# A change to a kernel

A Trainium2 kernel in Tile. Each change is traced through the code before it is run; then its result is given, and at the end why.

## The inputs

From the reference program:

~~~python
D_MODEL = 1024
BATCH = 1
SEQ = 1024
DEPTH = 1
GDN_HEADS = 4
GDN_HEAD_DIM = 128
GDN_WIDTH = GDN_HEADS * GDN_HEAD_DIM
GDN_CONV = 4
GDN_CHUNK = 64
DIL_HEADS = 8
DIL_HEAD_DIM = 64
DIL_WIDTH = DIL_HEADS * DIL_HEAD_DIM
DIL_PATTERNS = ((128, 1), (512, 4), (2048, 16))
BAND_BLOCK = 128
MIX_WIDTH = GDN_WIDTH + DIL_WIDTH
IN_COLS = 3 * GDN_WIDTH + GDN_WIDTH + 2 * GDN_HEADS + 3 * DIL_WIDTH
D_FF = 2816
FFN_CONV = 3
EPS = 1e-6
kernel_name = "hymba_gdn_dilated_convffn"
_drawn_inputs = setup_inputs
def setup_inputs(seed: int = 0) -> dict:
    key = jax.random.key(seed)
    ks = jax.random.split(key, 14)
    f32 = jnp.float32
    x = jax.random.normal(ks[0], (BATCH, SEQ, D_MODEL), f32)
    norm1_w = 1.0 + 0.02 * jax.random.normal(ks[1], (DEPTH, D_MODEL), f32)
    w_in = jax.random.normal(ks[2], (DEPTH, D_MODEL, IN_COLS), f32) * D_MODEL ** -0.5
    conv_qkv_w = jax.random.normal(ks[3], (DEPTH, GDN_CONV, 3 * GDN_WIDTH), f32) * GDN_CONV ** -0.5
    a_log = jnp.log(jax.random.uniform(ks[4], (DEPTH, GDN_HEADS), f32, 1.0, 16.0))
    dt = jnp.exp(jax.random.uniform(ks[5], (DEPTH, GDN_HEADS), f32, math.log(1e-3), math.log(1e-1)))
    dt_bias = dt + jnp.log(-jnp.expm1(-dt))
    gdn_norm_w = 1.0 + 0.02 * jax.random.normal(ks[6], (DEPTH, GDN_HEAD_DIM), f32)
    w_out = jax.random.normal(ks[7], (DEPTH, MIX_WIDTH, D_MODEL), f32) * MIX_WIDTH ** -0.5
    norm2_w = 1.0 + 0.02 * jax.random.normal(ks[8], (DEPTH, D_MODEL), f32)
    w_up = jax.random.normal(ks[9], (DEPTH, D_MODEL, 2 * D_FF), f32) * D_MODEL ** -0.5
    ffn_conv_w = jax.random.normal(ks[10], (DEPTH, FFN_CONV, 2 * D_FF), f32) * FFN_CONV ** -0.5
    w_down = jax.random.normal(ks[11], (DEPTH, D_FF, D_MODEL), f32) * D_FF ** -0.5
    final_norm_w = 1.0 + 0.02 * jax.random.normal(ks[12], (D_MODEL,), f32)
    return {"x": x, "norm1_w": norm1_w, "w_in": w_in, "conv_qkv_w": conv_qkv_w,
            "a_log": a_log, "dt_bias": dt_bias, "gdn_norm_w": gdn_norm_w, "w_out": w_out,
            "norm2_w": norm2_w, "w_up": w_up, "ffn_conv_w": ffn_conv_w, "w_down": w_down,
            "final_norm_w": final_norm_w}
def setup_inputs(seed=0):
    import zlib
    import numpy as np
    out = dict(_drawn_inputs(seed))
    spreads = {}
    factors = {'norm1_w': 3.633, 'gdn_norm_w': 6.476, 'norm2_w': 12.03, 'final_norm_w': 8.342}
    for name, (base, spread) in spreads.items():
        noise = np.random.default_rng([zlib.crc32(name.encode()), seed]).standard_normal(out[name].shape)
        drawn = base * np.exp(spread * noise) if base else spread * noise
        out[name] = __import__('jax').numpy.asarray(drawn.astype(out[name].dtype))
    for name, factor in factors.items():
        out[name] = (out[name] * factor).astype(out[name].dtype)
    return out
~~~

## The kernel

This version passes the check below. Parts that the changes do not touch are left out, as marked.

~~~python
import numpy as np
from contextlib import ExitStack
import concourse.bass as bass
import concourse.tile as tile
from concourse import mybir
F32 = mybir.dt.float32
F32R = mybir.dt.float32r
AF = mybir.ActivationFunctionType
OP = mybir.AluOpType
AX = mybir.AxisListType
PSUM = bass.MemoryType.PSUM
DRAM = bass.MemoryType.DRAM
P = 128
S = 1024
KT = 8
H = 4
NCH = 8
FT = 22
NEG = -1.0e30
APART = 0.5
KSLACK = 1.0
EPS = 1e-6
SLOTS = {"kT": 2, "kU": 2, "dv": 2, "dw": 2, "kt": 4, "uy": 5, "qa": 4, "ev": 2, "go": 2, "Xa": 7, "Xb": 9}
TURNS = {"kT*": ("kT", "kU"), "dv*": ("dv", "dw"), "X": ("Xa",) * 7 + ("Xb",) * 9}
HTAGS = ("kU", "kU", "dw", "dw", "kt", "kt", "kt", "kt", "uy", "uy", "uy", "uy", "uy", "qa", "qa", "qa", "qa",
         "ev", "ev", "go", "go") + ("Xa",) * 7
R1TAGS = ("kU", "kt", "qa", "uy", "kt", "qa", "uy", "ev", "kU", "dw", "uy")
R2TAGS = ("kt", "kt", "uy", "uy", "qa", "qa", "ev", "go", "go", "dw", "Xa")
PTAGS = ("Xb",) * 9 + ("Xa",) * 2
TOKEN = "pe"
SLACK = 3.0
HOP = 0.5
ASLACK = 1.2
MSLACK = 1.5
PSLACK = 0.5
TSLACK = 0.0, 0.0
URGENT = 400
MGAP = 0.6
DENSE = ([("k", 3), ("V", 0), ("V", 1)] + [(c, h) for h in range(4) for c in "qv"]
         + [("a", p, i) for p in range(4) for i in range(2)] + [("z", h) for h in range(4)])
class Weave:
    def __init__(self):
        self.pe = 0.0
        self.free = {}
        self.ready = {}
        self.made = {}
        self.used = {}
        self.rings = {}
        self.streams = []
        self.done = set()
    def add(self, level, gen):
        self.streams.append([self.pe, level, len(self.streams), gen])
    def slot(self, tile, tag, bufs):
        ring = self.rings.setdefault(tag, [])
        name = tile.tensor.name
        self.ready[name] = self.used.get(ring[-bufs], 0.0) if len(ring) >= bufs else 0.0
        ring.append(name)
        return tile
    def slot_free(self, tag, bufs):
        ring = self.rings.get(tag, [])
        return self.used.get(ring[-bufs], 0.0) - self.pe if len(ring) >= bufs else 0.0
    def account(self, engine, us, outs, ins, lag):
        names = [a.tensor.name for a in outs + ins]
        free = max(self.free.get(engine, 0.0), self.pe)
        t = max([free] + [d.get(n, 0.0) for n in names for d in (self.ready, self.made)]) + us
        self.free[engine] = free + us
        for n in names:
            self.used[n] = max(self.used.get(n, 0.0), t + lag)
        for a in outs:
            self.ready[a.tensor.name] = t + lag
    def product(self, us, out, *ins):
        names = [a.tensor.name for a in ins] + [out.tensor.name]
        self.pe = max([self.pe] + [self.ready.get(n, 0.0) for n in names]) + us
        for n in names:
            self.used[n] = max(self.used.get(n, 0.0), self.pe + 0.25)
        self.made[out.tensor.name] = self.pe + 0.25
    def need(self, *tiles, slack=0.0):
        return max([0.0] + [self.ready.get(t.tensor.name, 0.0) for t in tiles]) - self.pe + slack
    def until(self, name):
        while name not in self.done:
            yield 0.3
    def run(self):
        idle = 0
        while self.streams:
            ready = [s for s in self.streams if s[0] <= self.pe]
            if not ready:
                self.pe = min(s[0] for s in self.streams)
                idle += 1
                assert idle < 4000, [(s[3].__name__, s[0]) for s in self.streams]
                continue
            s = min(ready, key=lambda s: s[1:3])
            before = self.pe
            try:
# ... lines 94 to 98 left out
class Engine:
    def __init__(self, wv, eng, name, fixed, per, lag=0.28, first=None):
        self.args = wv, eng, name, fixed, per, lag, first
    def __getattr__(self, op):
        wv, eng, name, fixed, per, lag, first = self.args
        def call(*a, **kw):
            aps = [x for x in a + tuple(kw.values()) if hasattr(x, "tensor")]
            acc = [kw["accum_out"]] if "accum_out" in kw else []
            n = float(np.prod(aps[0].shape[1:]))
            us = 0.3 + 0.165 * n if kw.get("op") == OP.pow else fixed + per * n
            if acc:
                us += 0.3 if name == "scalar" else 0.085
            wv.account(name, us, aps[:1] + acc, aps[1:], lag)
            if first is None:
                return getattr(eng, op)(*a, **kw)
            with first(offset=URGENT):
                return getattr(eng, op)(*a, **kw)
        return call
def hybrid_layer(tc, I, out):
# ... lines 118 to 126 left out
    cp = es.enter_context(tc.tile_pool(name="cp", bufs=1))
    wp = es.enter_context(tc.tile_pool(name="wp", bufs=1))
    lp = es.enter_context(tc.tile_pool(name="lp", bufs=1))
    sp = es.enter_context(tc.tile_pool(name="sp", bufs=1))
    pp_ = es.enter_context(tc.tile_pool(name="pp", bufs=2, space=PSUM))
    dp = es.enter_context(tc.tile_pool(name="dp", bufs=1, space=DRAM))
    def tile_(pool, shape, dt, name, tag, bufs):
        return wv.slot(pool.tile(list(shape), dt, name=name, tag=tag, bufs=bufs), tag, bufs)
    turns = {}
    def A(name, tag, dt=F32, shape=(P, 1024)):
        if tag in TURNS:
            i = turns[tag] = turns.get(tag, -1) + 1
            tag = TURNS[tag][i % len(TURNS[tag])]
        return tile_(lp, shape, dt, name, tag, SLOTS[tag])
    def X(name, dt=F32R):
        return A(name, "X", dt)
    def const(name, shape, src=None):
        t = cp.tile(list(shape), F32, name=name)
        if src is not None:
            sy.dma_start(t, src)
        return t
    order = mybir.DependencyInfo(mybir.DependencyClass.NoSync, mybir.DependencyReason.DATA)
    def after(inst, anchor, reason="keeps a slot free until it is needed"):
        tc.add_manual_dep(inst.ins, anchor.ins.name, order, reason=reason)
    def mm(dst, lhs, rhs, us, start=True, stop=True, **kw):
        tc.stamp_issue_order_token(nc.tensor.matmul(dst, lhs, rhs, start=start, stop=stop, **kw).ins, TOKEN)
        wv.product(us, dst, lhs, rhs)
    def tp(dst, src):
        tc.stamp_issue_order_token(nc.tensor.transpose(dst, src, ident).ins, TOKEN)
        wv.product(0.11, dst, src)
    def mm3(dst, lhs, rhs, first, last, **kw):
        us = (rhs[0].shape[-1] + 32) / 2400
        mm(dst, lhs[0], rhs[0], us, first, False, **kw)
        mm(dst, lhs[0], rhs[1], us, False, False, **kw)
        mm(dst, lhs[1], rhs[0], us, False, last, **kw)
    def split(src, hi, lo):
        ac.activation(hi, src, AF.Copy)
        return ve.tensor_tensor(lo, src, hi.bitcast(F32), op=OP.subtract)
    def raw_weight(src, n=1024):
        st = tile_(wp, [P, n], F32, "wst", "wst", 2)
        sy.dma_start(st, src)
        return st
    def weight(src, n=1024, st=None):
        if st is None:
            st = raw_weight(src, n)
        hi = tile_(wp, [P, n], F32R, "whi", "whi", 2)
        lo = tile_(wp, [P, n], F32R, "wlo", "wlo", 2)
        split(st, hi, lo)
        return hi, lo
    def wk(src, st=None):
        return [t.rearrange("p (k m) -> p k m", k=KT) for t in weight(src, st=st)]
# ... lines 178 to 182 left out
    def rsqrt(dst, src, n):
        po_.tensor_tensor(dst, src, mhalf[:, :n], op=OP.pow)
    mixer = dp.tile([8, P, S], F32, name="mixer")
    mdram = dp.tile([H, 32, 1024], F32, name="mdram")
    gdram = dp.tile([NCH * H, P], F32, name="gdram")
    xdram = dp.tile([H, 32, 1024], F32, name="xdram")
    xtdram = dp.tile([H, 32, 1024], F32, name="xtdram")
    apark = dp.tile([4, 2, P, S], F32, name="apark")
    vpark = dp.tile([S, 512], F32, name="vpark")
    qpark = dp.tile([H, P, S], F32, name="qpark")
    atpark = dp.tile([H, P, S], F32, name="atpark")
    xpark = dp.tile([KT, P, S], F32, name="xpark")
    upark = dp.tile([FT, P, S], F32, name="upark")
    def bank(tag, name="ps"):
        return tile_(pp_, (P, 512), F32, name, tag, 2)
    def next_bank(tag, *tiles, slack=0.0):
        while max(wv.need(*tiles), wv.slot_free(tag, 2)) + slack > 1e-3:
            yield max(wv.need(*tiles), wv.slot_free(tag, 2)) + slack
        return bank(tag)
    def half(i):
        return slice(i * 512, i * 512 + 512)
    def v8(t):
        return t.rearrange("p (c t) -> p c t", c=NCH)
    warm = tile_(sp, [P, P], F32, "warm", "r1", 1)
    ve.memset(warm, 1.0)
    xs, xts = [], []
    acc = A("acc", "go")
    wk0 = []
    def split_x(xt, k, sl):
        hi, lo = xs[k]
        ac.activation(hi[:, sl], xt[:, sl], AF.Copy, scale=n1[:, k:k + 1])
        ve.scalar_tensor_tensor(lo[:, sl], xt[:, sl], n1[:, k:k + 1], hi[:, sl].bitcast(F32), op0=OP.mult,
                                op1=OP.subtract)
    for k in range(KT):
        xt = A("xt", ("kT*", "dv*")[k % 2])
        xts.append(xt)
        if k % 2 == 0:
            wst = tile_(wp, [P, 2, 384], F32, "wst", "wst", 2)
            whi, wlo = [A(nm, "uy", F32R, (P, 2, 384)) if k < 4 else A(nm, "kt", F32R, (P, 2, 384))
                        for nm in ("whi", "wlo")]
            wk0.append((whi, wlo))
        xs.append((X("xhi"), X("xlo")))
        if k == 0:
            sy.dma_start(wst[:, 0, :], I["w0"][0, :, 0])
# ... lines 227 to 233 left out
        else:
# ... lines 235 to 239 left out
            split_x(xt, k, slice(0, S))
        sq = A("sq", "qa")
        ac.activation(sq, xt, AF.Square)
        if k == 0:
# ... lines 244 to 267 left out
    ve.tensor_tensor(wba[:, :, :8], wba[:, :, :8], n1[:, :, None].to_broadcast([P, KT, 8]), op=OP.mult)
    barow = A("barow", "go")
    wbank = bank("atr", "warm")
    for _ in range(18):
        mm(wbank[:, :P], warm, warm, 0.3)
    pst = [bank(t) for t in ("hf", "asc", "ch") for _ in range(2)]
    def first():
        for k in range(KT):
            w = wk0[k // 2]
            for i in range(6) if k else (0, 2, 4, 1, 3, 5):
                yield wv.need(*xs[k], *w)
                m, h = divmod(i, 2)
                wm = [t[:, k % 2, m * P:(m + 1) * P] for t in w]
                mm3(pst[i], wm, [t[:, half(h)] for t in xs[k]], k == 0, k == KT - 1)
        wv.done.add("first")
# ... lines 283 to 285 left out
        yield wv.need(acc, slack=8.0)
# ... lines 287 to 304 left out
    beta = sp.tile([P, NCH, H], F32, name="beta")
    gc = sp.tile([P, NCH, H], F32, name="gc")
    ngam = sp.tile([P, NCH, H], F32, name="ngam")
    ngc = sp.tile([P, NCH, H], F32, name="ngc")
    def gates():
# ... lines 310 to 317 left out
        yield wv.need(barow, slack=2.0)
        pt = yield from next_bank("atr", barow)
# ... lines 320 to 324 left out
        ba = sp.tile([P, NCH, 8], F32, name="ba")
# ... lines 326 to 330 left out
        zt = sp.tile([P, NCH, H], F32, name="zt")
        ve.tensor_tensor(zt, ba[:, :, H:], dtb[:, None, :].to_broadcast([P, NCH, H]), op=OP.add)
        az = sp.tile([P, NCH, H], F32, name="az")
# ... lines 334 to 337 left out
        ea = sp.tile([P, H], F32, name="ea")
        ac.activation(ea, alog, AF.Exp)
        g = sp.tile([P, NCH, H], F32, name="g")
        ve.scalar_tensor_tensor(g, az, -1.0, ea[:, None, :].to_broadcast([P, NCH, H]), op0=OP.mult,
                                       op1=OP.mult)
        pt = yield from next_bank("atr", g)
# ... lines 344 to 353 left out
        wv.done.add("gates")
    def scaled(pair, name, by_class=False, tag="ev", t=None, hs=(0, 1)):
        if t is None:
            t = A(name, tag)
        for h in hs:
            sl = half(h)
            if by_class:
                ve.tensor_tensor(t[:, sl].rearrange("p (n c u) -> p n u c", n=4, c=4),
                                        pair[h].rearrange("p (n u c) -> p n u c", n=4, c=4),
                                        rstdB[:, sl].rearrange("p (n u c) -> p n u c", n=4, c=4), op=OP.mult)
            else:
                ve.tensor_tensor(t[:, sl], pair[h], rstdB[:, sl], op=OP.mult)
        return t
    klast = []
    kends = {}
    def conv_silu(xr, j, name, tag):
        y = A(name, tag)
        ac.activation(y, xr, AF.Copy, scale=gcw[:, j, 3:4])
        for d in (1, 2, 3):
            inst = ve.scalar_tensor_tensor(y[:, d:], xr[:, :S - d], gcw[:, j, 3 - d:4 - d], y[:, d:],
                                           op0=OP.mult, op1=OP.add)
            if j // 4 == 1 and d == 2 and klast:
                after(inst, klast[-1], "the keys before go first")
        if j // 4 != 1:
            ac.activation(y, y, AF.Silu)
            return y
        th = ac.activation(xr, y, AF.Tanh, scale=0.5)
        klast.append(ve.scalar_tensor_tensor(y, xr, 1.0, y, op0=OP.add, op1=OP.mult))
        kends[j - 4] = th, klast[-1]
        return y
    def silu2(xr, name):
        y = A(name, "ev")
        ac.activation(y, xr, AF.Tanh, scale=0.5)
        ve.scalar_tensor_tensor(y, y, 1.0, xr, op0=OP.add, op1=OP.mult)
        return y
    def small(name, bufs=2):
        return tile_(sp, (P, NCH), F32, name, name, bufs)
    G = [dict() for _ in range(H)]
    T = {}
    gated = {}
    def first_keys():
        xr = [scaled(pst[2 * h:2 * h + 2], "xr", tag=("ev", "ev", "qa")[h]) for h in range(3)]
        for h in range(3):
            T["k", h] = conv_silu(xr[h], 4 + h, "kT", "kT*")
            wv.add(3, kprep(h))
            yield wv.need(T["k", h])
    def dense():
# ... lines 401 to 403 left out
        srcs, tiles = [], 0
        for col in DENSE:
            if col[0] == "V":
                srcs += [I["wv"][j] for j in range(4)]
            else:
                srcs.append(I["wi"][tiles])
                tiles += 1
        place = [0]
        raw = [raw_weight(srcs[0])]
        nxt = [weight(None, st=raw.pop())]
        raw.append(raw_weight(srcs[1]))
        def take():
            w = nxt.pop()
            i = place[0] = place[0] + 1
            if i < len(srcs):
                nxt.append(weight(None, st=raw.pop()))
            if i + 1 < len(srcs):
                raw.append(raw_weight(srcs[i + 1]))
            return w
        def values_by_token(g):
# ... lines 424 to 432 left out
            for i in range(0, 4, 2):
                vx = A("vx", "ev", shape=(P, 2, 512))
                for e in range(2):
                    c = 4 * g + i + e
# ... lines 437 to 440 left out
        for i, col in enumerate(DENSE):
# ... lines 442 to 449 left out
            for hh in range(2):
                pt = bank("hf")
                yield wv.need(pt, *w)
                for k in range(KT):
                    mm3(pt, [t[:, k, :] for t in w], [t[:, half(hh)] for t in xs[k]], k == 0, k == KT - 1)
                    yield 0.0
                pair.append(pt)
                if hh == 0:
                    xr = A("aqkv" if kind == "a" else "xr", "go" if kind == "k" else "ev")
                scaled(pair, "xr", kind == "a", t=xr, hs=(hh,))
            if kind == "k":
                T["k", h] = conv_silu(xr, 4 + h, "kT", "kT*")
                wv.add(3, kprep(h))
            elif kind == "q":
                q = conv_silu(xr, h, "qT", "qa")
                wv.add(4, qprep(h, q))
            elif kind == "v":
                v = conv_silu(xr, 8 + h, "vT", "qa")
                wv.add(4, vprep(h, v))
            elif kind == "z":
                og = gated[h] = A("og", "kT*")
                sy.dma_start(og, mixer[h])
                ve.tensor_tensor(og, og, silu2(xr, "zz"), op=OP.mult)
# ... lines 473 to 476 left out
    def tokens(src, dst, scale=None, ss=None):
        for hh in range(2):
            pt = yield from next_bank("atr", src)
            for c in range(4):
                i = 4 * hh + c
                tp(pt[:, c * P:(c + 1) * P], src[:, i * P:(i + 1) * P])
            if dst is not None and scale is None:
                ua.activation(dst[:, half(hh)], pt, AF.Copy)
            for c in range(4):
                i = 4 * hh + c
                if scale is not None:
                    ua.activation(dst[:, i * P:(i + 1) * P], pt[:, c * P:(c + 1) * P], AF.Copy,
                                         scale=scale[:, i:i + 1])
                if ss is not None:
                    sq = tile_(sp, [P, P], F32, "sq", ("osq", "w2", "w3")[i % 3], 1)
                    ua.activation(sq, pt[:, c * P:(c + 1) * P], AF.Square, accum_out=ss[:, i:i + 1])
        return dst
    def kprep(h):
        d = G[h]
        kT = T["k", h]
        yield from wv.until("gates")
        yield wv.need(gc)
        dec = A("dec", ("dv", "dw")[h % 2])
        gend = small("gend")
        gel = small("gel")
# ... lines 502 to 514 left out
        ac.activation(ge, gel, AF.Exp)
        yield wv.need(kT, slack=SLACK + 1.5 * (h == 0))
        ssk = small("ssk")
        d["ktok"] = yield from tokens(kT, A("ktok", "kt"), None, ssk)
        ve.tensor_scalar(ssk, ssk, 4.0 * EPS, None, op0=OP.add)
        nk = small("nk", 4)
# ... lines 521 to 525 left out
        ve.tensor_tensor(ke, bp, eg, op=OP.mult)
        um = A("um", "uy", shape=(P, NCH, P))
        for c0 in range(0, NCH, 4):
            pt = yield from next_bank("atr", slack=KSLACK * (c0 == h == 0))
            for c in range(4):
                cs = slice((c0 + c) * P, (c0 + c + 1) * P)
                mm(pt[:, c * P:(c + 1) * P], kT[:, cs], kT[:, cs], 0.224)
            for c in range(4):
                i = c0 + c
# ... lines 535 to 537 left out
        for r in range(4):
            b = slice(32 * r, 32 * r + 32)
            sy.dma_start(md[r], um[b, :, b])
        d.update(kT=kT, dec=dec, ge=ge, nk=nk, bp=bp, ke=ke, um=um)
        wv.done.add(("k", h))
        if all(("k", i) in wv.done for i in range(H)):
            forward_sub()
    def qprep(h, qT):
        d = G[h]
        yield from wv.until(("k", h))
        yield wv.need(qT, slack=SLACK)
# ... lines 549 to 552 left out
        rsqrt(rq, ssq, NCH)
        at = A("at", "qa", shape=(P, NCH, P))
        for c0 in range(0, NCH, 4):
            pt = yield from next_bank("atr")
            for c in range(4):
                cs = slice((c0 + c) * P, (c0 + c + 1) * P)
                mm(pt[:, c * P:(c + 1) * P], d["kT"][:, cs], qT[:, cs], 0.224)
            for c in range(4):
                i = c0 + c
# ... lines 562 to 569 left out
    def vprep(h, vT):
        yield from wv.until(("q", h))
        yield wv.need(vT, slack=SLACK)
        G[h]["vtok"] = yield from tokens(vT, A("vtok", ("dv", "dw")[h % 2]), G[h]["nk"])
        wv.done.add(("v", h))
    def forward_sub():
        mt_t = A("mt", "go")
        sy.dma_start(mt_t, mdram.rearrange("h p f -> (h p) f"))
        mt = mt_t.rearrange("p (j i) -> p j i", j=32)
        xi_t = A("xi", "go")
        xi = xi_t.rearrange("p (i c) -> p i c", i=32)
        tmp = tile_(sp, [P, 256], F32, "tmp", "t1", 1)
# ... lines 582 to 598 left out
    def apart():
        while wv.pe < mlast[0] + MGAP:
            yield mlast[0] + MGAP - wv.pe
    def merge(pair, anchor):
# ... lines 603 to 605 left out
        yts = [G[h].pop("um") for h in hs2]
        x64 = A("x64", "go", shape=(P, 2, NCH, 64))
        after(po_.memset(x64, 0.0), anchor)
        xd = xdram[2 * pair:2 * pair + 2].rearrange("h (c r) (i j) -> r i (h c) j", r=4, i=32)
# ... lines 610 to 625 left out
                for a, b in halves:
                    mm(w1v[b, e, c, :], yts[e][a, c, b], x64[a, e, c, 0:32], 0.03)
            mlast[0] = wv.pe
        for b, op in ((halves[0][1], True), (halves[1][1], False)):
            if op:
                ac.activation(w1[b], w1v[b], AF.Copy)
            else:
                ve.tensor_copy(w1[b], w1v[b])
        y1p = bank(tag)
        yield wv.need(y1p, w1, slack=MSLACK)
        y1v = y1p.rearrange("p (h c j) -> p h c j", h=2, c=NCH)
        for e in range(2):
            yield from apart()
            for c in range(NCH):
                for a, b in halves:
                    mm(y1v[a, e, c, :], w1[b, e, c, :], yts[e][b, c, b], 0.03)
                b = halves[0][1]
                mm(y1v[b, e, c, :], yts[e][b, c, b], w1[b, e, c, :], 0.03)
            mlast[0] = wv.pe
        for a, b in halves:
            for e in range(2):
                ac.activation(yts[e][a, :, b], y1v[a, e], AF.Copy, scale=-1.0)
        ve.tensor_scalar(x64[32:64, :, :, 0:32], y1v[32:64], -1.0, None, op0=OP.mult)
        lo, up = slice(0, 64), slice(64, 128)
        w2p = [bank(tag) for _ in range(2)]
        yield wv.need(*w2p, x64, *yts, slack=MSLACK)
        w2 = []
        for e in range(2):
            yield from apart()
            w2v = w2p[e].rearrange("p (c j) -> p c j", c=NCH)
            for c in range(NCH):
                mm(w2v[up, c, :], yts[e][lo, c, up], x64[lo, e, c, :], 0.11)
            mlast[0] = wv.pe
            w2.append(tile_(sp, [P, NCH, 64], F32, "w2", "t2", 2))
            if e == 0:
                ac.activation(w2[e][up], w2v[up], AF.Copy)
            else:
                ve.tensor_copy(w2[e][up], w2v[up])
        for e in range(2):
            y2p = bank(tag)
            yield wv.need(y2p, w2[e], slack=MSLACK)
            yield from apart()
            y2v = y2p.rearrange("p (c j) -> p c j", c=NCH)
            for c in range(NCH):
                mm(y2v[lo, c, :], w2[e][up, c, :], yts[e][up, c, up], 0.11)
            mlast[0] = wv.pe
            if e == 0:
                ac.activation(yts[e][lo, :, up], y2v[lo], AF.Copy, scale=-1.0)
            else:
                ve.tensor_scalar(yts[e][lo, :, up], y2v[lo], -1.0, None, op0=OP.mult)
            G[hs2[e]]["yt"] = yts[e]
            wv.done.add(("m", hs2[e]))
    def chain_load(h, s):
        t = A("qat", "go" if s == 1 and h < 2 else "qa", shape=(P, 2, 512))
        sy.dma_start(t[:, 0, :], qpark[h][:, half(s)])
        sy.dma_start(t[:, 1, :], atpark[h][:, half(s)])
        return t
    ct = []
    def chain(h):
        for i in range(H):
            yield from wv.until(("m", i))
            yield from wv.until(("v", i))
        d = G[h]
        kT, ktok, vtok, yt, ge, rq, gq, ke = [d[n] for n in ("kT", "ktok", "vtok", "yt", "ge", "rq", "gq", "ke")]
        if not ct:
            ct.append(A("ct", "uy", shape=(P, 8, P)))
        sts = ct[0][:, 2 * h:2 * h + 2, :]
        qa = chain_load(h, 0)
        ps = bank(("asc", "ch")[h // 2])
        ms = small("ms", 4)
        tg = str(h)
        st = None
        for c in range(NCH):
            cs = slice(c * P, (c + 1) * P)
            if c == 2 and h < 2:
                qb = chain_load(h, 1)
            if c == 3 and h >= 2:
                yield from wv.until(("c", h - 2, 3))
                qb = chain_load(h, 1)
            if c == 4:
                qa = qb
            qT, at = [qa[:, i, (c % 4) * P:(c % 4 + 1) * P] for i in range(2)]
            if c == 0:
                r = vtok[:, cs]
                yield wv.need(ps, vtok, yt)
            else:
                yield wv.need(ps, st, slack=HOP)
                mm(ps[:, 0:P], kT[:, cs], st, 0.224)
                r = tile_(sp, [P, P], F32, "r", "r" + tg, 1)
                uv.scalar_tensor_tensor(r, ps[:, 0:P], ngam[:, c, h:h + 1], vtok[:, cs], op0=OP.mult, op1=OP.add)
                yield wv.need(r, slack=HOP)
            mm(ps[:, P:2 * P], yt[:, c, :], r, 0.224)
            w = tile_(sp, [P, P], F32, "w", "w" + tg, 1)
            if c < NCH - 1:
                wke = tile_(sp, [P, P], F32, "wke", "r" + tg, 1)
                uv.tensor_scalar(wke, ps[:, P:2 * P], ke[:, c:c + 1], None, op0=OP.mult)
            ua.activation(w, ps[:, P:2 * P], AF.Copy)
            if c < NCH - 1:
                yield wv.need(wke, slack=HOP)
                mm(ps[:, 2 * P:3 * P], ktok[:, cs], wke, 0.224)
                sn = sts[:, c % 2, :]
                if c == 0:
                    uv.tensor_copy(sn, ps[:, 2 * P:3 * P])
                else:
                    uv.scalar_tensor_tensor(sn, st, ge[:, c:c + 1], ps[:, 2 * P:3 * P], op0=OP.mult, op1=OP.add)
            yield wv.need(w, qa, slack=HOP)
            po = yield from next_bank("atr")
            if c:
                mm(po[:, P:2 * P], qT, st, 0.224)
            mm(po[:, :P], at, w, 0.224)
            ua.activation(vtok[:, cs], po[:, :P], AF.Copy, scale=rq[:, c:c + 1])
            if c:
                uv.scalar_tensor_tensor(vtok[:, cs], po[:, P:2 * P], gq[:, c:c + 1], vtok[:, cs], op0=OP.mult,
                                        op1=OP.add)
            if c < NCH - 1:
                st = sn
            osq = tile_(sp, [P, P], F32, "osq", "osq", 1)
            ua.activation(osq, vtok[:, cs], AF.Square, accum_out=ms[:, c:c + 1])
            wv.done.add(("c", h, c))
        ve.tensor_scalar(ms, ms, 1.0 / 128, EPS, op0=OP.mult, op1=OP.add)
        rsqrt(ms, ms, NCH)
        po_.tensor_tensor(v8(vtok), v8(vtok), ms[:, :, None].to_broadcast([P, NCH, P]), op=OP.mult)
        wv.add(1, finish(h, vtok))
    def finish(h, osb):
        for hh in range(2):
            pt = yield from next_bank("atr", osb)
            for c in range(4):
                i = 4 * hh + c
                tp(pt[:, c * P:(c + 1) * P], osb[:, i * P:(i + 1) * P])
            ot = tile_(sp, [P, 512], F32, "ot", "t2", 2)
            ac.activation(ot, pt, AF.Copy, scale=gw2)
            sy.dma_start(mixer[h][:, half(hh)], ot)
        wv.done.add(("o", h))
    def by_block(t):
        return t.rearrange("p (n c u) -> p n c u", n=NCH, c=4)
    def att_load(pi):
        qT, kT = [A(nm, "uy") for nm in ("qT", "kT")]
        for i, t in enumerate((qT, kT)):
            sy.dma_start(t, apark[pi, i])
        vn, vc = A("vn", "kt"), A("vc", "kt")
        cols = slice(pi * P, (pi + 1) * P)
        by_class = vpark.rearrange("(n u c) d -> c u n d", n=NCH, c=4)
        for c in range(4):
            sy.dma_start(v8(vn)[32 * c:32 * c + 32], by_class[c][:, :, cols])
        rows = vpark.rearrange("(b p c) d -> b p c d", b=2, c=4)
        for b in range(2):
            sy.dma_start(vc.rearrange("p (b c d) -> p b c d", b=2, c=4)[:, b], rows[b][:, :, cols])
        return qT, kT, vn, vc
    HALVES = (slice(0, 64), slice(64, 128))
    def attention():
        for h in range(2):
            yield from wv.until(("c", h, NCH - 1))
        mk = A("mk", "go", shape=(P, 448))
        sy.dma_start(mk, I["mk"])
        for h in range(H):
            yield from wv.until(("o", h))
        for g in range(2):
            yield from wv.until(("V", g))
        yield from wv.until(("a", 0, 1))
        cur = att_load(0)
        def scores(pair):
            for it, tag in zip(pair, ("asc", "atr")):
                n = it["n"]
                it["k0"] = max(n - 1, 0) * P
                it["near"] = (n + 1) * P - it["k0"]
                it["far"] = max(n - 1, 0) * 32
                it["wd"] = it["far"] + it["near"]
                it["ps"] = [bank(tag) for _ in range(2)]
            yield wv.need(*pair[0]["ps"], *pair[1]["ps"], pair[0]["q"], pair[0]["k"])
            for it in pair:
                n, k0, far, wd = it["n"], it["k0"], it["far"], it["wd"]
                for e, er in enumerate(HALVES):
                    mm(it["ps"][e][:, far:wd], it["q"][er, n * P:(n + 1) * P], it["k"][er, k0:k0 + wd - far],
                       0.00085 * (wd - far))
            for it in pair:
                n, far = it["n"], it["far"]
                for c in range(4 if far else 0):
                    o = slice(32 * c, 32 * c + 32)
                    for e, er in enumerate(HALVES):
                        mm(it["ps"][e][o, :far].rearrange("p (n u) -> p n u", u=32),
                           it["q"][er, n * P + 32 * c:n * P + 32 * c + 32], by_block(it["k"])[er, :far // 32, c, :],
                           0.00022 * far, tile_position=(64 * e, 32 * c))
                softmax(it)
        def softmax(it):
            pss, wd = it.pop("ps"), it["wd"]
            sm = it["sm"] = A("sm", "dv*", shape=(P, 2, 512))
            mx = tile_(sp, [P, 4], F32, "mx", "mx", 4)
            mn, den = mx[:, :2], mx[:, 2:]
            for e in range(2):
                uv.tensor_tensor_reduce(out=sm[:, e, :wd], in0=pss[e][:, :wd], in1=mk[:, 448 - wd:], scale=-0.125,
                                        scalar=-NEG, op0=OP.add, op1=OP.min, accum_out=mn[:, e:e + 1])
            for e in range(2):
                ua.activation(sm[:, e, :wd], sm[:, e, :wd], AF.Exp, bias=mn[:, e:e + 1], scale=-1.0,
                              accum_out=den[:, e:e + 1])
            uv.reciprocal(den, den)
            for e in range(2):
                uv.tensor_scalar(sm[:, e, :wd], sm[:, e, :wd], den[:, e:e + 1], None, op0=OP.mult)
        def turn(pair):
            pts = A("pt", "dv*", shape=(P, 4, 256))
            for b, (it, tag) in enumerate(zip(pair, ("asc", "atr"))):
                sm, near, far = it["sm"], it["near"], it["far"]
                nf = -(-far // P)
                it["pt"] = []
                for e in range(2):
                    pt = pts[:, 2 * b + e, :]
                    it["pt"].append(pt)
                    pp = bank(tag)
                    yield wv.need(pp, sm, slack=TSLACK[b])
                    for i in range(near // P):
                        tp(pp[:, i * P:(i + 1) * P], sm[:, e, far + i * P:far + (i + 1) * P])
                    for i in range(nf):
                        tp(pp[:, near + i * P:near + (i + 1) * P], sm[:, e, i * P:(i + 1) * P])
                    uv.tensor_copy(pt[:, :near], pp[:, :near])
                    for i in range(nf):
                        rows = min(far - i * P, P)
                        ua.activation(it["pb"][e][:rows, it["u"], i, :], pp[:rows, near + i * P:near + (i + 1) * P],
                                      AF.Copy)
        def values(pair):
            yield wv.need(pair[0]["po"], *pair[0]["pt"], slack=-PSLACK)
            for it in pair:
                u = it["u"]
                for i in range(it["near"] // P):
                    for e, er in enumerate(HALVES):
                        mm(it["po"][er, u * P:(u + 1) * P], v8(it["vn"])[:, it["k0"] // P + i, er],
                           it["pt"][e][:, i * P:(i + 1) * P], 0.11, u == 0 and i == 0, False, skip_group_check=True)
        def merge_classes(g):
            vcv = g["vc"].rearrange("p (b c d) -> p b c d", b=2, c=4)
            po, hh = g["po"], g["hh"]
            yield wv.need(*g["pb"], slack=-PSLACK)
            parts = (((0, 128, 0), (1, 64, 2)) if hh else ((0, 64, 2),))
            for b, rows, u in parts:
                for c in range(4):
                    for e, er in enumerate(HALVES):
                        mm(po[er].rearrange("p (u t) -> p u t", u=4)[:, u:, 32 * c:32 * c + 32],
                           vcv[:rows, b, c, er], g["pb"][e][:rows, u:, b, 32 * c:32 * c + 32], 0.11 - 0.028 * u,
                           False, c == 3 and b == hh, skip_group_check=True)
        def give(g):
            po, hh = g["po"], g["hh"]
            oT = tile_(sp, [P, 512], F32, "oT", "t2", 2)
            ve.tensor_copy(oT.rearrange("p (n u c) -> p n c u", n=4, c=4),
                           po.rearrange("p (n c u) -> p n c u", n=4, c=4))
            if g["pi"] < 3 or hh == 0:
                sy.dma_start(mixer[4 + g["pi"]][:, half(hh)], oT)
            else:
                last["oT"] = oT
            if hh == 1:
                wv.done.add(("o", 4 + g["pi"]))
        pipe = []
        def advance(pair):
            done = pipe.pop() if pipe else None
            if done is not None:
                yield from turn(done)
            if pair is not None:
                yield from scores(pair)
                pipe.append(pair)
            if done is not None:
                yield from values(done)
                if done[1]["u"] == 3:
                    yield from merge_classes(done[0]["g"])
                    give(done[0]["g"])
        for pi in range(4):
            q, k, vn, vc = cur
            for hh in range(2):
                if hh == 1 and pi < 3:
                    yield from wv.until(("a", pi + 1, 1))
                    cur = att_load(pi + 1)
                po = bank("ch")
                pb = [A("pb", "qa", shape=(P, 4, 1 + hh, P)) for _ in range(2)]
                if pi == 3 and hh == 1:
                    wv.done.add("last group")
                for t in pb:
                    for rows, b in (((slice(96, 128), 0), (slice(32, 64), 1)) if hh else ((slice(32, 64), 0),)):
                        po_.memset(t[rows, 0 if b < hh else 2, b, :], 0.0)
                g = dict(po=po, pb=pb, hh=hh, pi=pi, vc=vc)
                for u in (0, 2):
                    yield from advance([dict(n=4 * hh + i, u=i, q=q, k=k, vn=vn, po=po, pb=pb, g=g)
                                        for i in (u, u + 1)])
        yield from advance(None)
        wv.done.add("attention")
    ots = {}
    last = {}
    x1 = {}
    MORDER = (0, 4, 1, 5, 2, 6, 3, 7)
    def load_residual(m):
        x1[m] = A("x1", "kT")
        sy.dma_start(x1[m], I["xT"][m * P:(m + 1) * P, :])
    def mixer_splits():
        yield from wv.until("dense")
        load_residual(MORDER[0])
        load_residual(MORDER[1])
        wv.done.add("residual")
        for i in range(8):
            yield from wv.until(("o", i))
            ots[i] = (X("ohi"), X("olo"))
            if i < H:
                split(gated[i], *ots[i])
            else:
                src = A("ot", "ev")
                for h in range(2):
                    sl = half(h)
                    if i < 7 or h == 0:
                        sy.dma_start(src[:, sl], mixer[i][:, sl])
                    split(src[:, sl] if i < 7 or h == 0 else last["oT"], *[t[:, sl] for t in ots[i]])
            yield wv.need(*ots[i])
            wv.done.add(("ot", i))
    fcw = tile_(sp, (P, 2 * FT, 3), F32, "fcw", "fcw", 1)
    sy.dma_start(fcw, I["fcw"])
    n2 = const("n2", [P, KT], I["n2"])
    fw = const("fw", [P, KT], I["fw"])
    def out_proj():
        yield from wv.until("dense")
        ws = [wk(I["wo"][m]) for m in MORDER[:2]]
        yield from wv.until("last group")
        yield from wv.until("residual")
        pts = {}
        todo = [(k, j) for k in range(8) for j in range(2)]
        while todo:
            now = [a for a in todo if ("ot", a[0]) in wv.done and (a[1] == 0 or "attention" in wv.done)]
            if not now:
                yield 0.3
                continue
            k, j = now[0]
            todo.remove(now[0])
            m, w = MORDER[j], ws[j]
            if m not in pts:
                pts[m] = [bank(("hf", "ch")[j]) for _ in range(2)]
            for h in range(2):
                yield wv.need(pts[m][h], *w, *ots[k])
                mm3(pts[m][h], [t[:, k, :] for t in w], [t[:, half(h)] for t in ots[k]], k == 0, k == 7)
        for j, m in enumerate(MORDER):
            w = ws.pop(0)
            for h in range(2):
# ... lines 958 to 963 left out
                else:
                    pt = pts[m][h]
                ve.tensor_tensor(x1[m][:, half(h)], x1[m][:, half(h)], pt, op=OP.add)
            if j + 2 < 8:
                ws.append(wk(I["wo"][MORDER[j + 2]]))
                load_residual(MORDER[j + 2])
            elif j == 6:
# ... lines 971 to 975 left out
    B = {n: [None] * 4 for n in ("B11", "B21", "B22", "T1", "T2", "T3", "T4")}
    hcount = [0]
    def block(name, tag):
        t = A(name, tag, F32R, (P, 2, 512))
        return t[:, 0, :], t[:, 1, :]
    def hblock(name, i):
        b = B[name][i] = block(name, HTAGS[hcount[0]])
        hcount[0] += 1
        return b
    def split_block(b, src):
        ac.activation(b[0], src, AF.Copy)
        ve.tensor_tensor(b[1], src, b[0].bitcast(F32), op=OP.subtract)
    def residual(m):
        sy.dma_start(xpark[m], x1[m])
        t = hb[m] = A("hb", "dv")
        for h in range(2):
            ac.activation(t[:, half(h)], x1[m][:, half(h)], AF.Copy, scale=n2[:, m:m + 1])
# ... lines 993 to 1014 left out
    def rms2_power():
        ps = bank("atr")
        for c in range(NCH):
            mm(ps[:, c:c + 1], rstdB[:, c * P:(c + 1) * P], ones[:, :1], 0.224)
        rs = sp.tile([P, NCH], F32, name="rs")
        ve.tensor_scalar(rs, ps[:, :NCH], 1.0 / 1024, EPS, op0=OP.mult, op1=OP.add)
        rsqrt(rs, rs, NCH)
        return rs
    def rms2_spread(rs):
        for h in range(2):
            pb = bank("atr")
            for c in range(4):
                tp(pb[:, c * P:(c + 1) * P], rs[:, 4 * h + c:4 * h + c + 1].to_broadcast([P, P]))
            ve.tensor_copy(rstdB[:, half(h)], pb)
    W = {}
    raws = {}
    def load_up(n):
        raws[n] = []
        for gu in range(2):
            t = tile_(wp, [P, 1024], F32, "wst", "wst" if gu == 0 or n == 0 else "whi", 2)
            sy.dma_start(t, I["wu"][n, gu])
            raws[n].append(t)
    def up_weights(n, names):
        g, u = raws[n]
        w = W.setdefault(n, {})
        g0, g1, u0, u1 = g[:, :512], g[:, 512:], u[:, :512], u[:, 512:]
        if "A11" in names:
# ... lines 1042 to 1045 left out
            else:
                for name in ("A11", "S2", "S1"):
                    w[name] = block(name, "Xb")
            split_block(w["A11"], g0)
            ve.tensor_tensor(g0, g0, u0, op=OP.subtract)
            ve.tensor_tensor(u0, u0, u1, op=OP.add)
            split_block(w["S1"], u0)
        if "A22" in names:
            if n == 0:
                w["S2"] = block("S2", "Xb")
            ve.tensor_tensor(u0, u1, g0, op=OP.subtract)
            split_block(w["S2"], u0)
            pairs = [[A("pair", "Xb", F32R) for _ in range(2)] for _ in range(2)]
            split_block(pairs[0], g)
            ve.tensor_tensor(u0, g1, u0, op=OP.subtract)
# ... lines 1061 to 1063 left out
    def up_first():
        load_up(0)
        up_weights(0, ("A11", "S1"))
    PRODUCTS = {"P1": ("A11", "B11"), "P2": ("A12", "B21"), "P3": ("S4", "B22"), "P4": ("A22", "T4"),
                "P5": ("S1", "T1"), "P6": ("S2", "T2"), "P7": ("S3", "T3")}
    def up_product(n, name, pt, first=True, last=True, ks=range(4)):
        wn, hn = PRODUCTS[name]
        w = W[n][wn]
        for k in ks:
            yield wv.need(pt, w[0], w[1], *B[hn][k][:2])
            mm3(pt, [t[:, k * P:(k + 1) * P] for t in w[:2]], B[hn][k][:2], first and k == 0, last and k == 3,
                skip_group_check=True)
    def up(n, before):
        xg, xu = A("xg", "kT"), A("xu", "kT")
        pa = bank("asc", "pa")
        yield from up_product(n, "P1", pa, True, False)
        p1 = tile_(sp, [P, 512], F32, "p1", "t2", 2)
        ac.activation(p1, pa, AF.Copy)
        if before is not None:
            yield from before()
        pc = bank("ch", "pc")
        if before is None:
            yield from up_product(n, "P5", pc, True, False)
            pd = bank("hf", "pd")
# ... lines 1088 to 1090 left out
        ac.activation(u2, pa, AF.Copy)
        if before is None:
            yield from up_product(n, "P2", pd, False, ks=(3,))
            rs = rms2_power()
        else:
            yield from up_product(n, "P5", pc, True, False)
        yield from up_product(n, "P7", pa, False, False)
        if before is None:
            rms2_spread(rs)
        else:
# ... lines 1101 to 1108 left out
        def rest():
            yield from up_product(n, "P3", pc, False)
            ve.tensor_tensor(xg[:, half(1)], u2, pc, op=OP.add)
            del W[n]
            up_tail(n, xg, xu)
        ve.tensor_tensor(xu, xu, rstdB, op=OP.mult)
        last["rest"] = rest
    def up_tail(n, xg, xu):
        ys = []
        for gu, xr in ((1, xu), (0, xg)):
            j = gu * FT + n
            if gu == 0:
                ve.tensor_tensor(xr, xr, rstdB, op=OP.mult)
            y = A("y", "dv")
            ac.activation(y, xr, AF.Copy, scale=fcw[:, j, 2:3])
            for d in (1, 2):
                ve.scalar_tensor_tensor(y[:, d:], xr[:, :S - d], fcw[:, j, 2 - d:3 - d], y[:, d:],
                                               op0=OP.mult, op1=OP.add)
            ys.append(y)
        yu, yg = ys
        ac.activation(yg, yg, AF.Silu)
        ve.tensor_tensor(yg, yg, yu, op=OP.mult)
        sy.dma_start(upark[n], yg)
    UORDER = ("A11", "S1", "S2", "S3", "A12", "S4", "A22")
# ... lines 1133 to 1147 left out
    HT = FT // 2
# ... lines 1149 to 1152 left out
    LAST = 5
    def raw_tile(name, tag, src, n=2):
        t = tile_(wp, [P, n, 512], F32, name, tag, 2)
        sy.dma_start(t, src)
        return t
    def wd_rows(j, mg):
        v = I["wd"].rearrange("(e j p) c -> j p e c", e=2, p=P)
        return v[j, :, :, mg * 512:mg * 512 + 512]
    def acts(name, tag, j, hh):
        t = A(name, tag, shape=(P, 2, 512))
        sy.dma_start(t, upark.rearrange("(e j) p t -> j p e t", e=2)[j, :, :, half(hh)])
        return t
    def split_pair(src):
        hi, lo = [], []
        for d in (hi, lo):
            d.append(A("pr", PTAGS[pcount[0] % len(PTAGS)], F32R, (P, 2, 512)))
            pcount[0] += 1
        split_block((hi[0], lo[0]), src)
        return [(hi[0][:, i, :], lo[0][:, i, :]) for i in range(2)]
    def split_one(src, tag=None):
        if tag is None:
            tag = PTAGS[pcount[0] % len(PTAGS)]
            pcount[0] += 1
        t = A("pr", tag, F32R, (P, 2, 512))
        b = t[:, 0, :], t[:, 1, :]
        split_block(b, src)
        return b
    def prep(stage, j):
        if stage == 0:
            g = raw_tile("wd", ("wst", "whi")[j % 2], wd_rows(j, 0))
            r = R1[j] = acts("r1", R1TAGS[j], j, 0)
            ops[stage, j] = list(zip(split_pair(g), split_pair(r)))
            q = R2[j] = A("r2", R2TAGS[j], shape=(P, 2, 512))
            sy.dma_start(q[:, 0, :], upark[j][:, half(1)])
            ve.tensor_tensor(r[:, 0, :], q[:, 0, :], r[:, 0, :], op=OP.subtract)
# ... lines 1188 to 1207 left out
        else:
            a = raw_tile("wa", ("wst", "whi")[j % 2], wd_rows(j, 1)[:, 1:2], 1)
            ops[stage, j] = [(split_one(a[:, 0, :]), split_one(R1[j][:, 1, :], R2TAGS[j]))]
    def load_x1(mg, hh):
        for m in range(4 * mg, 4 * mg + 4):
            if not hh:
                x1h[m] = A("x1h", ("kT", "kT", "dv", "dv", "Xa", "Xa", "Xa", "Xa")[m])
            sy.dma_start(x1h[m][:, half(hh)], xpark[m][:, half(hh)])
    def down(pd, i, op, sl, first, last_):
        (whi, wlo), (hhi, hlo) = op
        c = slice(i * P, (i + 1) * P)
        mm3(pd[:, sl], (whi[:, c], wlo[:, c]), (hhi[:, sl], hlo[:, sl]), first, last_, skip_group_check=True)
    def part(m, hh, sl):
        return slice(512 * hh + sl.start, 512 * hh + sl.stop)
    def add_to(pd, m, hh, sl):
        x = x1h[m][:, part(m, hh, sl)]
        ve.tensor_tensor(x, x, pd[:, sl], op=OP.add)
    def complete(m, hh, sl):
        sp_ = part(m, hh, sl)
        x = x1h[m][:, sp_]
        sq = tile_(sp, [P, 512], F32, "sq3", "t2", 2)
        ac.activation(sq[:, sl] if m else rstdB[:, sp_], x, AF.Square)
        if m:
            ve.tensor_tensor(rstdB[:, sp_], rstdB[:, sp_], sq[:, sl], op=OP.add)
    def final_norm(hh, sl, tags, between=None):
# ... lines 1233 to 1239 left out
        rsqrt(rs[:, :n_], rs[:, :n_], n_)
        if between is not None:
            between()
        pb = bank(tags[1])
# ... lines 1244 to 1249 left out
    STEPS = [(s_, j) for s_ in range(4) for j in range(HT)]
    XLOADS = {6: (0, 0), 12: (1, 0), 14: (0, 1), 16: (1, 1)}
    ADDS = (((0, 0), (0, 0)), ((0, 1), (1, 1)), ((1, 1), (0, 1)))
    def mlp_down():
        yield from wv.until("up")
        whole = slice(0, 512)
        pa = [bank(t, "dw") for t in ("asc", "atr") for _ in range(2)]
        pb = [bank(t, "dw") for t in ("hf", "ch") for _ in range(2)]
        def down_step(stage, j):
            for e, (op, pds) in enumerate(zip(ops[stage, j], (pa, pb))):
# ... lines 1260 to 1281 left out
        def last_product(i, sl):
            for j in range(HT - LAST, HT):
                down(pa[i], i, ops[3, j][0], sl, False, j == HT - 1)
            add_to(pa[i], 4 + i, 0, sl)
            complete(4 + i, 0, sl)
# ... lines 1287 to 1312 left out
    def tile_of(c):
        return w[:, c:c + 128].reshape(8, 128, 128).transpose(1, 0, 2).reshape(128, 1024)
# ... lines 1315 to 1347 left out
def kernel(**inputs):
    import concourse.bacc as bacc
    from concourse.bass_utils import run_bass_kernel_spmd
    arrays = host_inputs(inputs)
    nc = bacc.Bacc("TRN2", target_bir_lowering=False, num_devices=1)
    I = {n: nc.dram_tensor(f"in_{n}", a.shape, mybir.dt.from_np(a.dtype), kind="ExternalInput").ap()
         for n, a in arrays.items()}
    out = nc.dram_tensor("out_xT", (1024, S), F32, kind="ExternalOutput").ap()
    with tile.TileContext(nc, schedule_with_timeline_sim=True) as tc:
        hybrid_layer(tc, I, out)
    r = run_bass_kernel_spmd(nc, [{f"in_{n}": a for n, a in arrays.items()}], core_ids=[0])
    return np.ascontiguousarray(r.results[0]["out_xT"].T).reshape(1, S, 1024)
~~~

## The check

Each version is built for the chip and then run in the instruction-level simulator with its race detector on. The run must end, and the outputs must be finite and agree with the reference within bounds. A version can fail by a data race, a semaphore race, a deadlock, NaN or inf, wrong values, a read of memory that it has not written, or a refusal by the build. The simulator fills memory that was never written with NaN and refuses most reads of bytes that still belong to an earlier tile. Tile gives a tile its slot at its first write; tiles of one tag take their slots in the order in which the code first writes them, while other ready work may be reordered; a deadlock over slots is found when the kernel is built. The race detector takes semaphore waits and drains, with what follows from them, as order. Queue order serves between TensorE's matmuls and transposes, except in the row-tile case below; on another engine it does not order a compute instruction's write after an earlier compute instruction's read, whatever the distance. It also counts as data races, when nothing orders them, two engines on one PSUM bank and 32-partition quadrant, reads included; two matmuls from different row tiles of one tiling mode into one bank and quadrant; and two Pool instructions in which different Q7 cores both read or both write the same 16 partitions, the cores being counted from each operand's start partition. A wait on an engine's compute instruction covers its earlier compute instructions. Most reads of SBUF or PSUM bytes last written under another tensor's name are refused, padding included.

## Change 1, to the kernel above

~~~diff
--- before.py
+++ after.py
@@ -20,12 +20,12 @@
 APART = 0.5
 KSLACK = 1.0
 EPS = 1e-6
-SLOTS = {"kT": 2, "kU": 2, "dv": 2, "dw": 2, "kt": 4, "uy": 5, "qa": 4, "ev": 2, "go": 2, "Xa": 7, "Xb": 9}
+SLOTS = {"kT": 2, "kU": 2, "dv": 2, "dw": 2, "kt": 4, "uy": 4, "ux": 1, "qa": 4, "ev": 2, "go": 2, "Xa": 7, "Xb": 9}
 TURNS = {"kT*": ("kT", "kU"), "dv*": ("dv", "dw"), "X": ("Xa",) * 7 + ("Xb",) * 9}
 HTAGS = ("kU", "kU", "dw", "dw", "kt", "kt", "kt", "kt", "uy", "uy", "uy", "uy", "uy", "qa", "qa", "qa", "qa",
          "ev", "ev", "go", "go") + ("Xa",) * 7
 R1TAGS = ("kU", "kt", "qa", "uy", "kt", "qa", "uy", "ev", "kU", "dw", "uy")
-R2TAGS = ("kt", "kt", "uy", "uy", "qa", "qa", "ev", "go", "go", "dw", "Xa")
+R2TAGS = ("kt", "kt", "uy", "ux", "qa", "qa", "ev", "go", "go", "dw", "Xa")
 PTAGS = ("Xb",) * 9 + ("Xa",) * 2
 TOKEN = "pe"
 SLACK = 3.0
@@ -688,7 +688,7 @@
         d = G[h]
         kT, ktok, vtok, yt, ge, rq, gq, ke = [d[n] for n in ("kT", "ktok", "vtok", "yt", "ge", "rq", "gq", "ke")]
         if not ct:
-            ct.append(A("ct", "uy", shape=(P, 8, P)))
+            ct.append(A("ct", "ux", shape=(P, 8, P)))
         sts = ct[0][:, 2 * h:2 * h + 2, :]
         qa = chain_load(h, 0)
         ps = bank(("asc", "ch")[h // 2])
@@ -821,7 +821,7 @@
             for e in range(2):
                 uv.tensor_scalar(sm[:, e, :wd], sm[:, e, :wd], den[:, e:e + 1], None, op0=OP.mult)
         def turn(pair):
-            pts = A("pt", "dv*", shape=(P, 4, 256))
+            pts = A("pt", "ux", shape=(P, 4, 256))
             for b, (it, tag) in enumerate(zip(pair, ("asc", "atr"))):
                 sm, near, far = it["sm"], it["near"], it["far"]
                 nf = -(-far // P)
@@ -873,12 +873,11 @@
         pipe = []
         def advance(pair):
             done = pipe.pop() if pipe else None
-            if done is not None:
-                yield from turn(done)
             if pair is not None:
                 yield from scores(pair)
                 pipe.append(pair)
             if done is not None:
+                yield from turn(done)
                 yield from values(done)
                 if done[1]["u"] == 3:
                     yield from merge_classes(done[0]["g"])
~~~

### Trace

1. The hunks in order.
 - `SLOTS`: `uy` goes from 5 to 4 slots, and a new tag `ux` has 1.
 - `R2TAGS[3]`: `uy` becomes `ux`.
 - `chain`: `ct` moves from `uy` to `ux`.
 - `turn`: `pts` moves from `dv*` (four slots alternating over `dv` and `dw`) to `ux`.
 - `advance`: `turn(done)` moves behind `scores(pair)`, which touches PSUM tags `asc` and `atr`.

2. Space. Each `lp` slot of these tags holds 4096 bytes per partition: `ct` is 8x128 fp32, `pts` is 4x256 fp32, and a block is 2x512. Five slots become 4+1, so the total does not change.

3. `ux` users, in order of first write: `ct`, one `pts` per `turn`, then `R2[3]`. `ct` is read as `st` until the chains end. Does `pts` come later? `attention` does `yield from wv.until(("o", h))` for all four heads before any `advance`, and `finish` is added only after each chain's loop. Each `pts` is read by `values(done)`, emitted right after its own `turn` and before the next one. `R2[3]` belongs to `prep`, in the down stage. One slot serves them all.

4. `dv*` during attention now holds only `sm`, two per pair. Trip 1 writes sm0, sm1. Trip 2 writes sm2, sm3 while the first two still wait for `turn`: four tiles in four slots. Trip 3 writes sm4, sm5 in the slots of sm0, sm1, whose last reads are the transposes of the `turn` emitted in trip 2. Those transposes precede trip 3's scores on PE, so no cycle forms.

5. PSUM in the new order. `scores` takes two `asc` and two `atr` banks, and `softmax` reads them with `uv.tensor_tensor_reduce` in the same call. `turn` then takes two of each, and each waits for that reduce, which does not depend on `turn`. The next `scores` waits for the copies out of `pp`. Those copies write `pts` and `pb`; `pts` waits for the preceding `values`, already earlier on PE. The order is acyclic, and Tile supplies the semaphores. In the final `advance(None)`, `scores` is skipped and `turn`, `values`, `merge_classes` run as before.

6. `uy` up to the end of attention. `whi`, `wlo` for k = 0 and 2 fill slots 0-3. The four `um` tiles reuse them after the first products. `att_load(0)` takes the slots of um0 and um1, `att_load(1)` those of um2 and um3, all after the chains. `att_load(2)` is called at pi = 1, hh = 1 and replaces pair 0's `qT`, `kT`, whose last readers are the pi = 0 scores, already emitted. Four slots suffice here.

7. `uy` in the down stage: R1 at j = 3, 6, 10 and R2 at j = 2 make four tiles. With `R2[3]` on `ux`, that count equals the new four.

8. `uy` in the up stage. `HTAGS` is unchanged and reads `"uy", "uy", "uy", "uy", "uy"` at indices 8-12. `hblock` takes `HTAGS[hcount[0]]` and counts up; `B` has 7 names x 4 entries = 28, and `HTAGS` has 2+2+4+5+4+2+2+7 = 28. So blocks 8 to 12 ask for five `uy` tiles against four slots. Can one of blocks 8 to 11 be dead before block 12 is written? The hblock calls lie in lines left out (`residual`), so the name at index 8 is not visible. The lifetime of each is: `up_product` reads `B[hn][k]` for each k of a product, `PRODUCTS` uses each of the seven B names once, and `up(n, ...)` runs per column tile n, with FT = 22. No printed line refills `B` between tiles.

9. Following that forward: block 12's `ac.activation(b[0], ...)` in `split_block` is its first write, and it needs the slot of one of blocks 8 to 11 released. The release of any of them depends on every accessor of its block, including the matmuls of `up(21)`. These stand behind `up(0)`'s matmuls on PE, where TOKEN stamps the issue order and matmuls complete in order, as the Trainium skill states for TensorE. `up(0)` also reads block 12, as every B entry is needed for its seven products. So the first write of block 12 waits for `up(21)`, which waits behind `up(0)`, which waits for block 12. That closes a cycle, regardless of which B names hold indices 8 to 11. It would resolve only if one of blocks 8 to 11 were finished before block 12 is written, which the reuse across n excludes.

10. Weighing. The attention reordering and the `ux` tenants hold. The five `uy` blocks of `HTAGS` in four slots are a cycle on every schedule, and slot deadlocks are found at build time, before any data could go wrong. The unseen lines make the exact index-to-name mapping uncertain. The forecast is a deadlock over `uy` slots.

Verdict before the run: it deadlocks (chance of passing: 3 in 100).

### Result

The version deadlocked.

~~~text
DeadlockException: Deadlock detected!
Tile T4_5415 (needed by I-5416, InstActivation from kernel.py::113) is waiting for a slot of tag 'uy' of pool 'lp' (bufs=4); all of that tag's slots are held by B21_5408, T1_5330, T2_5405, T3_5411.
Tile x1_5563 (needed by I-5564, InstDMACopy from kernel.py::113) is waiting for a slot of tag 'kT' of pool 'lp' (bufs=2); all of that tag's slots are held by x1_5397, x1_5485.
Tile hb_5566 (needed by I-5567, InstActivation from kernel.py::113) is waiting for a slot of tag 'dv' of pool 'lp' (bufs=2); all of that tag's slots are held by hb_5400, hb_5488.
Tile wst_5906 (needed by I-5907, InstDMACopy from kernel.py::113) is waiting for a slot of tag 'whi' of pool 'wp' (bufs=2); all of that tag's slots are held by A11_5649, wst_5770.
Tile wst_6041 (needed by I-6042, InstDMACopy from kernel.py::113) is waiting for a slot of tag 'wst' (without tag= or offset=, a tile's tag is its name) of pool 'wp' (bufs=2); all of that tag's slots are held by wst_5768, wst_5904.
Tile pair_5896 (needed by I-5900, InstTensorTensor from kernel.py::113) is waiting for a slot of tag 'Xb' of pool 'lp' (bufs=9); all of that tag's slots are held by A11_5883, S1_5885, S2_5755, S2_5884, pair_5759, pair_5760, pair_5761, pair_5762, pair_5895.
If the tiles on a line above must be live at the same time, raise bufs= for their tag or give some of them another tag.
  line 1355, in kernel: with tile.TileContext(nc, schedule_with_timeline_sim=True) as tc:
~~~

## Trying a fix

Steps 8 and 9 found it: T4_5415, likely `HTAGS[12]`, wants a fifth `uy` slot; T1_5330, T2_5405, B21_5408 and T3_5411 hold `bufs=4`. The `SLOTS` cut set it off. One block must use `ux`; index 8, likely T1, has its last read before P7.

~~~diff
--- before.py
+++ after.py
@@ -23,5 +23,5 @@
 SLOTS = {"kT": 2, "kU": 2, "dv": 2, "dw": 2, "kt": 4, "uy": 4, "ux": 1, "qa": 4, "ev": 2, "go": 2, "Xa": 7, "Xb": 9}
 TURNS = {"kT*": ("kT", "kU"), "dv*": ("dv", "dw"), "X": ("Xa",) * 7 + ("Xb",) * 9}
-HTAGS = ("kU", "kU", "dw", "dw", "kt", "kt", "kt", "kt", "uy", "uy", "uy", "uy", "uy", "qa", "qa", "qa", "qa",
+HTAGS = ("kU", "kU", "dw", "dw", "kt", "kt", "kt", "kt", "ux", "uy", "uy", "uy", "uy", "qa", "qa", "qa", "qa",
          "ev", "ev", "go", "go") + ("Xa",) * 7
 R1TAGS = ("kU", "kt", "qa", "uy", "kt", "qa", "uy", "ev", "kU", "dw", "uy")
~~~

`HTAGS` now asks for four `uy` and one `ux`, matching `SLOTS`, and space is unchanged. The `ux` order becomes `ct`, every `pts`, the block, then `R2[3]`. The block follows `out_proj`'s todo loop, which needs "attention" done, so the last `pts` can drain. The other lines of the message look like waiting behind T4. The risk is an unseen placement of the preps around the last `up`, or a second fault the build never reached. Chance of passing: 87 in 100.

The patched version passed the check.

The pass confirms that one block on `ux` cures the fault; the patched version was not run on a chip. It keeps the whole change and adds only slot reuse on `ux`. "must use `ux`" holds only while `SLOTS` stays as changed: `"uy": 5` would also give five blocks their slots, at 4096 more bytes per partition, for which no run here shows room. The forecast's order omits a tile: `split_one(R1[j][:, 1, :], R2TAGS[j])` takes `ux` again at j = 3. T1 at index 8 was a guess at left-out lines, marked likely.

## Why change 1 failed

The rule, from the code and the build's message: blocks that must be live together need a slot each, since Tile gives a slot again only after the last use of its tile. `hblock` takes one tag of `HTAGS` per block, and the blocks stay in `B` for every `n` of `up`. In the passing kernel `"uy": 5` protected these lines.

On a chip. The build stops while the instructions are being ordered, so no program exists and nothing reaches a chip.

The trace in hindsight. The forecast was right, and by the real cause. Step 8 decided it, with the count of `HTAGS` against the slots, and step 9 traced the cycle correctly. The lists in steps 3 and 7 each omit a tile: in the down stage `split_one(R1[j][:, 1, :], R2TAGS[j])` asks once more for `ux` at j = 3 and for `uy` at j = 2, which the patched version's pass shows to be harmless. Steps 8 and 9 rested partly on left-out lines: the `hblock` calls and the loop that runs `up`. The message settles that the waiting block is T4; that T1 stands at index 8 remains likely, by its number. The patched version keeps the order in `advance` and the `ux` tenants of steps 3 to 5, so its pass bears those steps out for the check, though no run tested either hunk alone.

To carry over. When a tag's `bufs` is lowered and one tenant moved off it, recount every table and call that hands out that tag, here `HTAGS` as well as `R2TAGS`, and compare the tiles live together with the slots left.
